# A change to a kernel

A Trainium2 kernel in raw Bass. Each change is traced through the code before it is run; then its result is given, and at the end why.

## The inputs

From the reference program:

~~~python
D_MODEL = 2048
BATCH = 1
SEQ = 512
DEPTH = 2
CHUNK = 64
EPS = 1e-6
NUM_BUCKETS = 32
MAX_DISTANCE = 1024
N_ATTN_HEADS = 16
A_HEADS = N_ATTN_HEADS
A_KV_HEADS = 4
A_HEAD_DIM = D_MODEL // 32
A_WIDTH = A_HEADS * A_HEAD_DIM
A_KV_WIDTH = A_KV_HEADS * A_HEAD_DIM
A_WINDOW = 128
B_HEADS = 4
B_QK_DIM = D_MODEL // 16
B_V_DIM = D_MODEL // 8
B_QK_WIDTH = B_HEADS * B_QK_DIM
B_V_WIDTH = B_HEADS * B_V_DIM
B_CONV = 4
C_HEADS = N_ATTN_HEADS
C_HEAD_DIM = D_MODEL // 16
C_WIDTH = C_HEADS * C_HEAD_DIM
C_LATENT = D_MODEL // 4
C_IDX_HEADS = 8
C_IDX_DIM = D_MODEL // 32
C_TOPK_MAX = 256
C_QUERY_BLOCK = 128
EVEN_WIDTHS = (A_WIDTH, A_KV_WIDTH, A_KV_WIDTH, A_WIDTH,
               B_QK_WIDTH, B_QK_WIDTH, B_V_WIDTH, B_HEADS, B_HEADS, B_V_WIDTH, B_V_WIDTH)
EVEN_IN = sum(EVEN_WIDTHS)
EVEN_OUT = A_WIDTH + B_V_WIDTH
ODD_WIDTHS = (C_WIDTH, C_LATENT, C_IDX_HEADS * C_IDX_DIM, C_IDX_DIM, C_IDX_HEADS, C_WIDTH)
ODD_IN = sum(ODD_WIDTHS)
def setup_inputs(seed: int = 0) -> dict:
    key = jax.random.key(seed)
    ks = jax.random.split(key, 24)
    ne = (DEPTH + 1) // 2
    no = DEPTH // 2
    f32 = jnp.float32
    def nrm(k, shape, scale):
        return jax.random.normal(k, shape, f32) * scale
    def gain(k, shape):
        return 1.0 + 0.02 * jax.random.normal(k, shape, f32)
    return {
        'x': nrm(ks[0], (BATCH, SEQ, D_MODEL), 1.0),
        'rel_bias': nrm(ks[1], (NUM_BUCKETS, N_ATTN_HEADS), 0.3),
        'norm_even': gain(ks[2], (ne, D_MODEL)),
        'w_in_even': nrm(ks[3], (ne, D_MODEL, EVEN_IN), D_MODEL ** -0.5),
        'a_q_norm': gain(ks[4], (ne, A_HEAD_DIM)),
        'a_k_norm': gain(ks[5], (ne, A_HEAD_DIM)),
        'a_sinks': nrm(ks[6], (ne, A_HEADS), 0.5),
        'b_conv_w': nrm(ks[7], (ne, B_CONV, 2 * B_QK_WIDTH), B_CONV ** -0.5),
        'b_conv_b': nrm(ks[8], (ne, 2 * B_QK_WIDTH), 0.02),
        'b_i_bias': nrm(ks[9], (ne, B_HEADS), 0.1),
        'b_f_bias': jnp.linspace(3.0, 6.0, B_HEADS, dtype=f32)[None, :] + nrm(ks[10], (ne, B_HEADS), 0.1),
        'b_out_norm': gain(ks[11], (ne, B_V_WIDTH)),
        'w_out_even': nrm(ks[12], (ne, EVEN_OUT, D_MODEL), EVEN_OUT ** -0.5),
        'norm_odd': gain(ks[13], (no, D_MODEL)),
        'w_in_odd': nrm(ks[14], (no, D_MODEL, ODD_IN), D_MODEL ** -0.5),
        'c_kv_norm': gain(ks[15], (no, C_LATENT)),
        'c_w_uk': nrm(ks[16], (no, C_LATENT, C_HEAD_DIM), C_LATENT ** -0.5),
        'c_w_uv': nrm(ks[17], (no, C_HEADS, C_LATENT, C_HEAD_DIM), C_LATENT ** -0.5),
        'c_q_norm': gain(ks[18], (no, C_HEAD_DIM)),
        'c_k_norm': gain(ks[19], (no, C_HEAD_DIM)),
        'w_out_odd': nrm(ks[20], (no, C_WIDTH, D_MODEL), C_WIDTH ** -0.5),
    }
def setup_inputs(seed=0):
    import zlib
    import numpy as np
    out = dict(_drawn_inputs(seed))
    spreads = {}
    factors = {'norm_even': 4.534,
     'a_q_norm': 8.0,
     'a_k_norm': 8.0,
     'a_sinks': 8.0,
     'b_conv_b': 8.0,
     'b_i_bias': 200.0,
     'b_out_norm': 7.924,
     'norm_odd': 4.739,
     'c_kv_norm': 8.0,
     'c_q_norm': 8.0,
     'c_k_norm': 8.0}
    for name, (base, spread) in spreads.items():
        noise = np.random.default_rng([zlib.crc32(name.encode()), seed]).standard_normal(out[name].shape)
        drawn = base * np.exp(spread * noise) if base else spread * noise
        out[name] = __import__('jax').numpy.asarray(drawn.astype(out[name].dtype))
    for name, factor in factors.items():
        out[name] = (out[name] * factor).astype(out[name].dtype)
    return out
~~~

## The kernel

This version passes the check below. Parts that the changes do not touch are left out, as marked.

~~~python
from contextlib import ExitStack
import numpy as np
import concourse.bass as bass
from concourse import mybir
F32 = mybir.dt.float32
F32R = mybir.dt.float32r
BF16 = mybir.dt.bfloat16
BYTES = {F32: 4, F32R: 4, BF16: 2}
ALU = mybir.AluOpType
ACT = mybir.ActivationFunctionType
AX = mybir.AxisListType.X
P = 128
D = 2048
T = 512
KT = D // P
# ... lines 16 to 21 stand in the diff
M_HEADS, M_QK, M_V = 4, 128, 256
C_HEADS, C_DIM, C_LAT, C_IH, C_ID, TOPK = 16, 128, 512, 8, 64, 128
LT = C_LAT // P
K0 = 0
GATES = 4
A0 = 5
M0 = A0 + 2 * A_PAIRS
E0 = M0 + 8 * M_HEADS
# ... lines 30 to 37 stand in the diff
def _cols(n):
    global NCOL
    NCOL += n
    return NCOL - n
G_EVEN = _cols(KT)
G_ODD = _cols(KT)
G_AQ = _cols(1)
G_AK = _cols(1)
G_LAT = _cols(LT)
G_CQ = _cols(1)
G_CK = _cols(1)
SINKS = _cols(8 * A_PAIRS)
# ... lines 50 to 54 left out
NBUCKET = 32
class Panel:
    def __init__(self, base, j=0, per=0):
        self.n = base + per * j
        self.slot = base % 2
        self.fills = base // 2 + (per // 2) * j + 1
        self.primed = not isinstance(self.n, int) or self.n >= 2
class OwnSteps:
    def __init__(self, eng, sem):
        self.eng, self.sem, self.base, self.k = eng, sem, 0, 0
    def mark(self, ins):
        ins.then_inc(self.sem, 1)
        self.k += 1
    def settle(self):
        self.eng.wait_ge(self.sem, self.base + self.k)
    def link(self, ins):
        self.mark(ins)
        self.settle()
    def enter(self, i, first, per):
        self.start = self.base + self.k
        self.base, self.k, self.per = self.start + (i - first) * per, 0, per
    def leave(self, count):
        assert self.k == self.per, (self.k, self.per)
        self.base, self.k = self.start + count * self.per, 0
# ... lines 79 to 96 left out
EVEN, ODD = Unit(True), Unit(False)
def trunk_program(nc, panels, xT, cols_in, const_src, onehot_in, rel_in, wuk_src, outT):
# ... lines 99 to 107 left out
    def zone(start):
        at = [start]
# ... lines 110 to 115 left out
        place.at = at
# ... lines 117 to 121 left out
    raw = [fixed(f"raw{i}", [P, KT, P]) for i in range(2)]
    wh = [fixed(f"wh{i}", [P, KT, P], F32R) for i in range(2)]
    wl = [fixed(f"wl{i}", [P, KT, P], F32R) for i in range(2)]
# ... lines 125 to 138 left out
    iwt = fixed("iwt", [P, TT, C_IH])
    v8 = fixed("v8", [P, 8])
    region = top[0]
# ... lines 142 to 184 left out
    zm.at[0] = early_end
# ... lines 186 to 196 left out
    zo = zone(region)
    V = zo("V", [P, TT, C_HEADS * C_DIM])
    kk = zo("kk", [P, T])
    q_c = zo("q_c", [P, T])
    zf_c = zo("zf_c", [P, T])
    s_o = zo.at[0]
    S_c = zo("S_c", [P, 1280])
    pt_o = zo.at[0]
# ... lines 205 to 207 left out
    sq_c = zo("sq_c", [P, T])
    mask_c = zo("mask_c", [P, 1280], BF16)
    th_c = os_c
    zq = zone(s_o)
    kfc = zq("kfc", [P, T])
    zq = zone(pt_o)
    ksqc = zq("ksqc", [P, T])
    krc = zq("krc", [P, T])
    zq = zone(region)
# ... lines 217 to 225 stand in the diff
    latf = zx("latf", [P, LT, T])
    sc = zx("sc", [P, 1152])
    wuk = zx("wuk", [P, LT, C_DIM])
    assert zx.at[0] <= xs_at + 4 * KT * T
    zt = zone(region)
# ... lines 231 to 235 left out
    SC_AT = {1: 0, 2: 256, 3: 640}
# ... lines 237 to 239 left out
    ones = const[:, ONES:ONES + P]
# ... lines 241 to 243 left out
    with ExitStack() as ctx:
        B = [ctx.enter_context(nc.psum_tensor(f"B{i}", [P, T], F32)) for i in range(8)]
        def sem(name):
            return ctx.enter_context(nc.semaphore(name))
        raw_in = [sem("raw_in0"), sem("raw_in1")]
        (hi_done, lo_done, mm_done, evac_done, h_hi, h_lo, const_in, tab_in, tab_mm, tab_sb, tab_out, toep_out,
         x_sq, x_ss, ss_mm, ss_rt, setup, identb_ok, rstd_ok) = map(sem, (
             "hi_done lo_done mm_done evac_done h_hi h_lo const_in tab_in tab_mm tab_sb tab_out toep_out "
             "x_sq x_ss ss_mm ss_rt setup identb_ok rstd_ok").split())
        x_in = [sem(f"x_in{i}") for i in range(4)]
        (ksq_ok, kss_mm, krt_ok, kd_ok, vT_mm, vA_ok, gate_f, gate_u, gate_a, acol_mm, acol_ok) = map(sem, (
            "ksq_ok kss_mm krt_ok kd_ok vT_mm vA_ok gate_f gate_u gate_a acol_mm acol_ok").split())
        (sq_ok, qss_mm, rtq_ok, lg_mm, bias_in, negm_ok, sk_ok, p_ok, pt_mm, pt_ok, pv_mm, os_ok, oT_mm, cat_ok,
         th_ok) = map(sem, ("sq_ok qss_mm rtq_ok lg_mm bias_in negm_ok sk_ok p_ok pt_mm pt_ok pv_mm os_ok oT_mm "
                            "cat_ok th_ok").split())
        (m_par, m_conv, m_cth, m_qk, m_bc, m_st, m_T, m_E, m_sel, m_P, m_vT, m_vA, m_gth, m_num, m_h, m_hsq, m_ss,
         m_rtk, m_cat, m_em) = map(sem, ("m_par m_conv m_cth m_qk m_bc m_st m_T m_E m_sel m_P m_vT m_vA m_gth m_num m_h "
                                   "m_hsq m_ss m_rtk m_cat m_em").split())
# ... lines 262 to 271 stand in the diff
        def pt_of(u, j):
            return 4 * j if u.even else 4 * A_PAIRS + ODD.banks * j
        block = ctx.enter_context(nc.Block())
        @block.sync
        def _(sp):
            def load(pn):
                if pn.primed:
                    sp.wait_ge(lo_done, pn.n - 1)
                sp.dma_start(raw[pn.slot][:, :, :].rearrange("p k c -> p (k c)"),
# ... lines 281 to 289 left out
            with sp.Fori(1, NPANEL // 2) as i:
# ... lines 291 to 293 left out
        def _(pool):
# ... lines 295 to 306 left out
            for c in range(1, 4):
                pool.wait_ge(x_sq, c + 1)
                pool.tensor_tensor(ss4[:, :, :], ss4[:, :, :], sq4[:, :, :], ALU.add).then_inc(x_ss, 1)
# ... lines 310 to 322 left out
            with pool.Fori(1, M_HEADS + 1) as made:
                pool.wait_ge(cat_ok, A_PAIRS)
                pool.wait_ge(m_E, made)
                for s in range(TT):
                    blk = E[:, EOFF[s]:EOFF[s] + P]
                    last = pool.affine_select(out=blk, in_=blk, pattern=[[1, P]], compare_op=ALU.is_ge, fill=0.0,
                                              base=0, channel_multiplier=-1)
# ... lines 330 to 337 left out
            def even_out(i, last=False):
                for s in range(2):
                    m = 2 * i + s
                    pool.wait_ge(evac_done, E0 + m + 1)
                    pool.dma_start(x1T[bass.ds(m, 1), :, :].rearrange("a p n -> p (a n)"),
                                   xs[:, bass.ds(m, 1), :].rearrange("p a n -> p (a n)")).then_inc(x1_out, 16)
# ... lines 344 to 346 left out
                    own.link(pool.tensor_tensor(ptmp[:, :], tile, tile, ALU.mult))
                    add = pool.tensor_tensor(ssum[:, :], ssum[:, :], ptmp[:, :], ALU.add)
                    add.then_inc(x1_ss, 1) if last and s else own.link(add)
            with pool.Fori(0, KT // 2 - 1) as i:
# ... lines 351 to 353 left out
            even_out(KT // 2 - 1, last=True)
            pool.wait_ge(x1_out, 16 * KT)
            pool.wait_ge(h_lo, 3 * KT)
            pool.dma_start(wuk[:, :, :], wuk_src).then_inc(wuk_in, 16)
            def load_bias_c(h):
# ... lines 359 to 364 stand in the diff
            pool.wait_ge(pv_mm, A_PAIRS + C_HEADS)
            load_res(x1T, 0, 0)
            load_res(x1T, 1, 1)
            def odd_out(i, last=False):
                for s in range(2):
# ... lines 370 to 375 left out
            with pool.Fori(0, KT // 2 - 1) as i:
# ... lines 377 to 381 left out
        def _(pe):
            def mm(out, lhsT, rhs, start=True, stop=True):
                return nc.tensor.matmul(out, lhsT, rhs, start=start, stop=stop)
            def main_panel(pn, conv=None, between=None):
                pe.wait_ge(lo_done, pn.n + 1)
                if pn.primed:
                    pe.wait_ge(evac_done, pn.n - 1)
                acc, w1, w2 = B[pn.slot], wh[pn.slot], wl[pn.slot]
                for k in range(KT):
                    if between and k in between:
                        between[k]()
                    if conv is not None:
                        pe.wait_ge(h_lo, KT * conv + k + 1)
                    mm(acc[:, :], w1[:, k, :], hh[:, k, :], k == 0, False)
                    mm(acc[:, :], w1[:, k, :], hl[:, k, :], False, False)
                    last = mm(acc[:, :], w2[:, k, :], hh[:, k, :], False, k == KT - 1)
                last.then_inc(mm_done, 1)
# ... lines 399 to 403 left out
            def logits(u, j):
                q, sq, k = (None, sq_a, kd) if u.even else (q_c, sq_c, kk)
                pe.wait_ge(sq_ok, u_of(u, j) + 1)
# ... lines 407 to 411 left out
                for b, t, h, w, bank, c, _ in u.blocks:
                    dst = B[bank][:, c:c + w]
# ... lines 414 to 418 left out
                    else:
                        mm(dst, q_c[:, t * P:(t + 1) * P], kk[:, 0:w], True, False)
                        mask = mask_c[:, ODD.blocks[t][6]:ODD.blocks[t][6] + w]
                    last = mm(dst, identb[:, :], mask, False, True)
                last.then_inc(lg_mm, 1)
            def transpose_weights(u, j):
                S = S_a if u.even else S_c
                pe.wait_ge(p_ok, u_of(u, j) + 1)
                n = len(u.pv)
                for i, (b, s, _) in enumerate(u.pv):
                    last = nc.tensor.transpose(B[2 + i // 4][:, (i % 4) * P:(i % 4 + 1) * P], S[:, s:s + P], ident)
                    if i % 4 == 3 or i == n - 1:
                        last.then_inc(pt_mm, 1)
            def weighted_values(u, j):
                PT, n = PT_a if u.even else PT_c, len(u.pv)
                for i, (b, _, vt) in enumerate(u.pv):
                    if i % 4 == 0:
                        pe.wait_ge(pt_ok, pt_of(u, j) + i // 4 + 1)
                    if u.even:
                        rhs = vA[:, vt, bass.ds((j // 2) * A_DIM, A_DIM)]
                    else:
                        rhs = V[:, vt, bass.ds(j * C_DIM, C_DIM)]
# ... lines 441 to 446 stand in the diff
            pe.wait_ge(const_in, 32)
            pe.wait_ge(tab_in, 32)
            mm(B[2][0:16, 0:512], rel_sb[:, :], once[:, 0:512])
            mm(B[3][0:16, 0:NREL - 512], rel_sb[:, :], once[:, 512:NREL]).then_inc(tab_mm, 1)
            def sum_squares():
                pe.wait_ge(x_ss, 3)
                for k in range(4):
                    last = mm(B[7][:, :], ones, ss4[:, k, :], k == 0, k == 3)
                last.then_inc(ss_mm, 1)
            main_panel(Panel(0), conv=0)
            main_panel(Panel(1), between={8: sum_squares})
            main_panel(Panel(2))
            for p in range(2):
                if p:
                    main_panel(Panel(3))
                pe.wait_ge(ksq_ok, p + 1)
                mm(B[2 + p][:, :], block1, ksq[p][:, :]).then_inc(kss_mm, 1)
            pe.wait_ge(evac_done, 3)
            transpose4(B[4], vf[0]).then_inc(vT_mm, 1)
            main_panel(Panel(4))
            pe.wait_ge(evac_done, 4)
            transpose4(B[5], vf[1]).then_inc(vT_mm, 1)
            def gate_columns():
                pe.wait_ge(gate_a, 1)
                for t in range(TT):
                    last = nc.tensor.transpose(B[7][:, 4 * t:4 * t + 4], ga[:, t * P:(t + 1) * P], ident[0:4, 0:4])
                last.then_inc(acol_mm, 1)
            main_panel(Panel(5))
            main_panel(Panel(6), between={8: gate_columns})
            pe.wait_ge(kd_ok, 2)
            pe.wait_ge(setup, 1)
            pe.wait_ge(identb_ok, 1)
# ... lines 479 to 500 stand in the diff
                    pe.wait_ge(gate_a, 2)
                mm(B[5][:, :], selcur[:, :], rows[:, 0, :])
                mm(B[6][:, :], selcur[:, :], rows[:, 1, :]).then_inc(m_bc, 1)
                pe.wait_ge(m_qk, 2 * h + 2)
                for s, (bank, c) in enumerate([(2, 0), (3, 0), (4, 0), (3, 384)]):
                    last = mm(B[bank][:, c:c + T - s * P], ks[:, s * P:(s + 1) * P], qs[:, s * P:T])
                last.then_inc(m_st, 1)
                main_panel(pn[3])
                if first:
                    pe.wait_ge(cat_ok, A_PAIRS)
                pe.wait_ge(evac_done, pn[2].n + 1)
                transpose4(B[7], mvf[0]).then_inc(m_vT, 1)
                main_panel(pn[4])
# ... lines 514 to 516 left out
                main_panel(pn[5])
# ... lines 518 to 532 left out
                main_panel(pn[7], between={2: head_squares})
            head(0, first=True)
            with pe.Fori(1, M_HEADS) as h:
                head(h)
            main_panel(Panel(E0), conv=1)
            main_panel(Panel(E0 + 1))
            with pe.Fori(1, KT // 2) as i:
                main_panel(Panel(E0, i, 2))
                main_panel(Panel(E0 + 1, i, 2))
            main_panel(Panel(IKW), conv=2)
            pe.wait_ge(x1_ss, 1)
            mm(B[7][:, :], ones, ssum[:, :]).then_inc(ss_mm, 1)
            main_panel(Panel(IKW + 1))
            main_panel(Panel(IKW + 2))
            pe.wait_ge(evac_done, IKW + 1)
            pe.wait_ge(ss_rt, 2)
            for t in range(TT):
                last = nc.tensor.transpose(B[7][:, C_IH * t:C_IH * (t + 1)], iwf[:, t * P:(t + 1) * P],
                                           ident[0:C_IH, 0:C_IH])
            last.then_inc(iw_mm, 1)
# ... lines 553 to 579 stand in the diff
                if g == 0:
                    pe.wait_ge(latl_ok, LT)
                    pe.wait_ge(evac_done, U0)
                    pe.wait_ge(rl_ok, 3 * C_IH)
                if g >= 2:
                    pe.wait_ge(evac_done, pn.n - 1)
                w1 = wh[pn.slot][:, :, :].rearrange("p (c a) n -> p c (a n)", c=LT)
                w2 = wl[pn.slot][:, :, :].rearrange("p (c a) n -> p c (a n)", c=LT)
                for t in range(TT):
                    dst = B[4 * (g % 2) + t][:, :]
                    tok = slice(t * P, (t + 1) * P)
                    for c in range(LT):
                        mm(dst, lath[:, c, tok], w1[:, c, :], c == 0, False)
                        mm(dst, lath[:, c, tok], w2[:, c, :], False, False)
                        last = mm(dst, latl[:, c, tok], w1[:, c, :], False, c == LT - 1)
                last.then_inc(mm_done, 1)
            pe.wait_ge(wuk_in, 16)
            pe.wait_ge(evac_done, U0 + 3)
# ... lines 598 to 608 stand in the diff
            with pe.Fori(1, C_HEADS) as j:
                unit(ODD, O0, j)
            main_panel(Panel(F0), conv=3, between={
                13: lambda: transpose_weights(ODD, C_HEADS - 1),
                14: lambda: weighted_values(ODD, C_HEADS - 1),
                15: lambda: outputs(ODD, C_HEADS - 1)})
            main_panel(Panel(F0 + 1))
            with pe.Fori(1, KT // 2) as i:
                main_panel(Panel(F0, i, 2))
                main_panel(Panel(F0 + 1, i, 2))
        @block.scalar
        def _(act):
            own = OwnSteps(act, act_own)
            A = nc.scalar.activation
            def split_hi(pn):
                act.wait_ge(raw_in[pn.slot], 16 * pn.fills)
                if pn.primed:
                    act.wait_ge(mm_done, pn.n - 1)
                A(wh[pn.slot][:, :, :], raw[pn.slot][:, :, :], ACT.Copy).then_inc(hi_done, 1)
            def act_hi(k, gain=None):
                A(hh[:, k, :], xs[:, k, :], ACT.Copy, scale=col(gain + k) if gain is not None else 1.0)\
                    .then_inc(h_hi, 1)
# ... lines 631 to 636 stand in the diff
                    A(sq_a[0:64, :], qm[0:64, 0, :], ACT.Square)
# ... lines 638 to 645 stand in the diff
                    act.wait_ge(pt_mm, pt_of(u, j) + i + 1)
                    w = min(T, P * len(u.pv) - i * T)
                    A(PT[:, i * T:i * T + w], B[2 + i][:, 0:w], ACT.Copy).then_inc(pt_ok, 1)
            def after_z(u, j, last=False):
                base = (A0 if u.even else O0) + 1
# ... lines 651 to 654 left out
                if not last:
                    split_hi(Panel(base + 2, j, 2))
                else:
                    for k in range(KT - 1):
                        act.wait_ge(cat_ok, A_PAIRS + k + 1)
                        act_hi(k)
                act.wait_ge(evac_done, Panel(base, j, 2).n + 1)
# ... lines 662 to 672 left out
            for c in range(4):
# ... lines 674 to 678 left out
                A((sq4 if c else ss4)[:, :, :], xs[:, 4 * c:4 * c + 4, :], ACT.Square).then_inc(x_sq, 1)
# ... lines 680 to 688 left out
            for p in range(2):
                split_hi(Panel(2 + p))
                act.wait_ge(evac_done, p + 1)
                A(ksq[p][:, :], kf[p][:, :], ACT.Square).then_inc(ksq_ok, 1)
# ... lines 693 to 705 left out
            A(gu[:, :], gu[:, :], ACT.Ln, bias=ones[0:4, 0:1]).then_inc(gate_u, 1)
# ... lines 707 to 714 left out
            def head(h, first=False, last=False):
                pn = [Panel(M0 + u, h, 8) for u in range(10)]
                def ahead(u):
                    act.wait_ge(mm_done, pn[u].n + 1)
                    split_hi(pn[u + 2])
# ... lines 720 to 785 left out
            def ahead(n):
                act.wait_ge(mm_done, n + 1)
                split_hi(Panel(n + 2))
            act.wait_ge(ss_mm, 2)
            A(rt_tmp[:, :], B[7][:, :], ACT.Sqrt, bias=epsc[:, :], scale=1.0 / D).then_inc(ss_rt, 1)
            for n in range(IKW, IKW + 3):
                ahead(n)
            act.wait_ge(iw_mm, 1)
            A(iwt[:, :, :].rearrange("p t h -> p (t h)"), B[7][:, 0:TT * C_IH], ACT.Copy,
              scale=float(C_IH) ** -0.5).then_inc(iw_ok, 1)
            for n in range(IKW + 3, CKV):
                ahead(n)
            done = 0
            def relu_scores(t):
# ... lines 800 to 829 stand in the diff
            with act.Fori(1, C_HEADS - 1) as j:
                after_q(ODD, j)
                after_z(ODD, j)
            after_q(ODD, C_HEADS - 1)
            after_z(ODD, C_HEADS - 1, last=True)
            move_blocks(ODD, C_HEADS - 1)
            act.wait_ge(cat_ok, A_PAIRS + KT)
            act_hi(KT - 1)
            split_hi(Panel(F0 + 1))
            with act.Fori(0, KT // 2 - 1) as i:
# ... lines 840 to 843 left out
        def _(dve):
            own = OwnSteps(dve, dve_own)
            V_ = nc.vector
            def split_lo(pn):
                dve.wait_ge(hi_done, pn.n + 1)
                V_.tensor_tensor(wl[pn.slot][:, :, :], raw[pn.slot][:, :, :], wh[pn.slot][:, :, :].bitcast(F32),
                                 ALU.subtract).then_inc(lo_done, 1)
            def evac(pn, out, rows_=slice(0, P), out_rows=None):
                dve.wait_ge(mm_done, pn.n + 1)
                return V_.tensor_tensor(out, B[pn.slot][rows_, :], rstd[rows_, :], ALU.mult)
            def act_lo(k, phase, gain=None):
                dve.wait_ge(h_hi, KT * phase + k + 1)
                hi = hh[:, k, :].bitcast(F32)
                if gain is None:
                    ins = V_.tensor_tensor(hl[:, k, :], xs[:, k, :], hi, ALU.subtract)
                else:
                    ins = V_.scalar_tensor_tensor(hl[:, k, :], xs[:, k, :], col(gain + k), hi, ALU.mult, ALU.subtract)
                ins.then_inc(h_lo, 1)
            def after_q(u, j, first=False):
                base = A0 if u.even else O0
                pn = Panel(base, j, 2)
                if u.even:
                    evac(pn, qm[0:64, 0, :], slice(0, 64))
                    evac(pn, qm[64:128, 1, :], slice(64, 128)).then_inc(evac_done, 1)
                else:
                    evac(pn, q_c[:, :]).then_inc(evac_done, 1)
                split_lo(Panel(base + 2, j, 2))
                if not first:
                    normalise(u, j - 1)
            def normalise(u, j):
                n, OS = u.nb, os_a if u.even else os_c
                dve.wait_ge(p_ok, u_of(u, j) + 1)
                tot = sums
                if u.even:
                    own.link(V_.tensor_tensor(esink[:, 0:n], sums[:, 0:n], esink[:, 0:n], ALU.add))
                    tot = esink
                own.link(V_.reciprocal(rinv[:, 0:n], tot[:, 0:n]))
                dve.wait_ge(pv_mm, u_of(u, j) + 1)
                V_.tensor_tensor(OS[:, :].rearrange("p (b d) -> p b d", b=n),
                                 B[6][:, :].rearrange("p (b d) -> p b d", b=n),
                                 rinv[:, 0:n].unsqueeze(2).to_broadcast([P, n, u.ow]), ALU.mult).then_inc(os_ok, 1)
            def gate_out(u, j):
                dve.wait_ge(oT_mm, u_of(u, j) + 1)
                V_.scalar_tensor_tensor(xs[:, bass.ds(j, 1), :].rearrange("p a n -> p (a n)"), B[7][:, :], 0.5,
                                        (sz_a if u.even else zf_c)[:, :], ALU.mult, ALU.mult).then_inc(cat_ok, 1)
            def after_z(u, j, first=False, last=False):
                base = (A0 if u.even else O0) + 1
# ... lines 891 to 897 left out
                evac(Panel(base, j, 2), zf[:, :]).then_inc(evac_done, 1)
# ... lines 899 to 909 left out
                if u.even:
# ... lines 911 to 915 left out
                    V_.tensor_tensor(sink_arg[:, :], negm[:, :], ns, ALU.subtract).then_inc(sk_ok, 1)
# ... lines 917 to 940 left out
            for p in range(2):
                evac(Panel(p), kf[p][:, :]).then_inc(evac_done, 1)
                split_lo(Panel(2 + p))
            for p in range(2):
                evac(Panel(2 + p), vf[p][:, :]).then_inc(evac_done, 1)
# ... lines 946 to 957 left out
            evac(Panel(GATES), gf[:, :], slice(32, 36)).then_inc(evac_done, 1)
# ... lines 959 to 962 left out
            V_.tensor_scalar(gf[:, :], gf[:, :], cols[0:4, F_BIAS:F_BIAS + 1], None, ALU.add).then_inc(gate_f, 1)
# ... lines 964 to 967 left out
            V_.tensor_tensor(ga[:, :], gi[:, :], gb[:, :], ALU.subtract).then_inc(gate_a, 1)
            dve.wait_ge(gate_a, 1)
            own.link(V_.tensor_tensor_scan(rows[:, 0, :], ga[:, :], ga[:, :], 0.0, ALU.max, ALU.max))
            V_.tensor_tensor(rows[:, 1, :], gb[:, :], rows[:, 0, :], ALU.add).then_inc(gate_a, 1)
            after_q(EVEN, 0, first=True)
            dve.wait_ge(acol_mm, 1)
            after_z(EVEN, 0, first=True)
            with dve.Fori(1, A_PAIRS) as j:
                own.enter(j, 1, EVEN_STEPS)
                after_q(EVEN, j)
                after_z(EVEN, j)
            own.leave(A_PAIRS - 1)
            def head(h, first=False, last=False):
                pn = [Panel(M0 + u, h, 8) for u in range(10)]
                if first:
                    dve.wait_ge(acol_ok, 1)
                own.mark(V_.tensor_copy(hp[:, :], cols[:, bass.ds(M_PAR + 12 * h, 12)]))
                own.mark(V_.tensor_copy(acur[:, :], acol[:, bass.ds(TT * h, TT)]))
                V_.tensor_copy(selcur[:, :], const[0:4, bass.ds(SEL + P * h, P)]).then_inc(m_par, 1)
                if first:
                    own.mark(V_.memset(cx[:, 0:3], 0.0))
                own.settle()
# ... lines 990 to 997 stand in the diff
                    for tap in range(3):
                        ins = V_.scalar_tensor_tensor(cy[:, :], cx[:, tap:tap + T], hp[:, 4 * u + tap:4 * u + tap + 1],
                                                      cy[:, :], ALU.mult, ALU.add)
# ... lines 1001 to 1006 stand in the diff
                for s in range(TT):
                    ins = V_.tensor_scalar(Tm[:, EOFF[s]:EOFF[s] + T - s * P], B[5][:, s * P:T], acur[:, s:s + 1], 0.0,
                                           ALU.subtract, ALU.max)
                ins.then_inc(m_T, 1)
                evac(pn[3], mvf[1][:, :]).then_inc(evac_done, 1)
                split_lo(pn[5])
                dve.wait_ge(m_st, h + 1)
                dve.wait_ge(m_sel, h + 1)
                for s, (bank, c) in enumerate([(2, 0), (3, 0), (4, 0), (3, 384)]):
                    w = T - s * P
                    e = E[:, EOFF[s]:EOFF[s] + w]
                    ins = V_.scalar_tensor_tensor(e, B[bank][:, c:c + w], 0.25 * float(M_QK) ** -0.5, e,
                                                  ALU.mult, ALU.mult)
                ins.then_inc(m_P, 1)
                for v in range(2):
                    if v:
                        dve.wait_ge(m_gth, 4 * h + 1)
                    evac(pn[4 + v], ogf[:, :]).then_inc(evac_done, 1)
                    split_lo(pn[6 + v])
# ... lines 1026 to 1030 left out
                for w in range(2):
                    ins = V_.tensor_tensor(hn[w][:, :], B[2 + w][:, :], dd[:, :], ALU.mult)
                    own.mark(ins) if w == 0 else ins.then_inc(m_h, 1)
                for v in range(2):
                    if v == 0:
                        dve.wait_ge(m_gth, 4 * h + 2)
                    evac(pn[6 + v], ogf[:, :]).then_inc(evac_done, 1)
# ... lines 1038 to 1052 left out
                    V_.scalar_tensor_tensor(xs[:, bass.ds(A_PAIRS + 2 * h + v, 1), :].rearrange("p a n -> p (a n)"),
                                            hn[v][:, :], 0.25, G[v][:, :], ALU.mult, ALU.mult).then_inc(m_cat, 1)
# ... lines 1055 to 1063 left out
            def even_out(i, last=False):
                for s in range(2):
# ... lines 1066 to 1068 left out
                    V_.tensor_tensor(xs[:, bass.ds(2 * i + s, 1), :].rearrange("p a n -> p (a n)"), B[pn.slot][:, :],
                                     res[s][:, :], ALU.add).then_inc(evac_done, 1)
                    if not (last and s):
                        split_lo(Panel(E0 + 2 + s, i, 2))
            with dve.Fori(0, KT // 2 - 1) as i:
# ... lines 1074 to 1077 left out
            split_lo(Panel(IKW + 1))
            dve.wait_ge(ss_rt, 2)
            V_.reciprocal(rstd[:, :], rt_tmp[:, :]).then_inc(rstd_ok, 1)
            dve.wait_ge(rstd_ok, 1)
            own.mark(evac(Panel(IKW), ik[0:64, :], slice(0, 64)))
            own.mark(evac(Panel(IKW), ik[64:128, :], slice(0, 64)))
            evac(Panel(IKW), iwf[:, :], slice(64, 72)).then_inc(evac_done, 1)
            split_lo(Panel(IKW + 2))
# ... lines 1086 to 1133 stand in the diff
                V_.scalar_tensor_tensor(latf[:, c, :], latf[:, c, :], col(G_LAT + c), latr[:, :], ALU.mult, ALU.mult)\
                    .then_inc(lat_ok, 1)
            for c in range(LT):
# ... lines 1137 to 1158 stand in the diff
                .then_inc(kk_ok, 1)
            after_z(ODD, 0, first=True)
            with dve.Fori(1, C_HEADS - 1) as j:
                own.enter(j, 1, ODD_STEPS)
                after_q(ODD, j)
                after_z(ODD, j)
            own.leave(C_HEADS - 2)
            after_q(ODD, C_HEADS - 1)
            after_z(ODD, C_HEADS - 1, last=True)
            for k in range(6, KT - 1):
                act_lo(k, 3)
            normalise(ODD, C_HEADS - 1)
            gate_out(ODD, C_HEADS - 1)
            act_lo(KT - 1, 3)
            split_lo(Panel(F0 + 1))
            def odd_out(i, last=False):
                for s in range(2):
# ... lines 1176 to 1180 left out
                    V_.tensor_tensor(yt[s][:, :], B[pn.slot][:, :], res[s][:, :], ALU.add).then_inc(evac_done, 1)
# ... lines 1182 to 1190 left out
def buckets():
    rel = np.arange(NREL) - (T - 1)
    half, exact = NBUCKET // 2, NBUCKET // 4
# ... lines 1194 to 1197 left out
def kernel(**inputs):
# ... lines 1199 to 1202 left out
    def columns(w, c, n=P):
        return w[:, c:c + n].reshape(KT, P, n).transpose(1, 0, 2)
    we, wo = a["w_in_even"][0], a["w_in_odd"][0]
    panels = np.zeros((NPANEL, P, KT * P), f32)
    def put(n, block):
        panels[n].reshape(P, KT, P)[:, :, :block.shape[2]] = block
    for i in range(4):
        put(K0 + i, columns(we, 1024 + P * i))
    put(GATES, columns(we, 4608, 4))
    panels[GATES].reshape(P, KT, P)[:, :, 32:36] = columns(we, 4612, 4)
    for j in range(A_PAIRS):
        put(A0 + 2 * j, columns(we, P * j))
        put(A0 + 2 * j + 1, columns(we, 1536 + P * j))
    for h in range(M_HEADS):
        for u, c in enumerate([2560 + P * h, 3072 + P * h, 3584 + 256 * h, 3712 + 256 * h, 4616 + 256 * h,
                               4744 + 256 * h, 5640 + 256 * h, 5768 + 256 * h]):
            put(M0 + 8 * h + u, columns(we, c))
    iq_c = 2048 + 512
    ik_c = iq_c + C_IH * C_ID
    cz_c = ik_c + C_ID + C_IH
    put(IKW, columns(wo, ik_c, C_ID + C_IH))
    for i in range(4):
        put(IQ0 + i, columns(wo, iq_c + P * i))
        put(CKV + i, columns(wo, 2048 + P * i))
# ... lines 1227 to 1233 stand in the diff
        put(F0 + m, columns(a["w_out_odd"][0], P * m))
    cols = np.zeros((P, NCOL), f32)
    cols[:, G_EVEN:G_EVEN + KT] = a["norm_even"][0].reshape(KT, P).T
    cols[:, G_ODD:G_ODD + KT] = a["norm_odd"][0].reshape(KT, P).T
    cols[:, G_AQ] = np.concatenate([a["a_q_norm"][0]] * 2)
    cols[:, G_AK] = np.concatenate([a["a_k_norm"][0]] * 2)
    cols[:, G_LAT:G_LAT + LT] = a["c_kv_norm"][0].reshape(LT, P).T
    cols[:, G_CQ] = a["c_q_norm"][0]
    cols[:, G_CK] = a["c_k_norm"][0]
    sinks = np.broadcast_to(a["a_sinks"][0].reshape(A_PAIRS, 1, 2), (A_PAIRS, TT, 2))
    cols[:, SINKS:SINKS + 8 * A_PAIRS] = sinks.reshape(1, -1)
# ... lines 1245 to 1279 left out
~~~

## The check

Each version is built for the chip and then run in the instruction-level simulator with its race detector on. The run must end, and the outputs must be finite and agree with the reference within bounds. A version can fail by a data race, a semaphore race, a deadlock, NaN or inf, wrong values, a read of memory that it has not written, or a refusal by the build. The simulator fills memory that was never written with NaN and refuses most reads of bytes that still belong to an earlier tile.

## Change 1, to the kernel above

~~~diff
--- before.py
+++ after.py
@@ -16,6 +16,7 @@
 TT = T // P
 EPS = 1e-6
 NEG = -1e30
+UNROLL = 4
 TAKEN = -3e38
 FUTURE = -1e38
 A_DIM, A_PAIRS, A_KV = 64, 8, 4
@@ -30,8 +31,9 @@
 IKW = E0 + KT
 IQ0 = IKW + 1
 CKV = IQ0 + 4
-U0 = CKV + LT
-O0 = U0 + 4
+Q0 = CKV + LT
+U0 = Q0 + 1
+O0 = U0 + 3
 F0 = O0 + 2 * C_HEADS
 NPANEL = F0 + KT
 NCOL = 0
@@ -217,9 +219,10 @@
     iq = zq("iq", [P, TT, T])
     ik = zq("ik", [P, T])
     iwf = zq("iwf", [C_IH, T])
-    rl = [zq(f"rl{i}", [P, T]) for i in range(2)]
+    rl = [zq(f"rl{i}", [P, T]) for i in range(4)]
     latsq = zq("latsq", [P, LT, T])
     latr = zq("latr", [P, T])
+    assert zq.at[0] <= region + 4 * TT * C_HEADS * C_DIM
     zx = zone(xs_at)
     lath = zx("lath", [P, LT, T], F32R)
     latl = zx("latl", [P, LT, T], F32R)
@@ -262,10 +265,12 @@
         res_in = [sem("res_in0"), sem("res_in1")]
         x1_out = sem("x1_out")
         y_out = [sem("y_out0"), sem("y_out1")]
-        (iw_mm, iw_ok, isc_mm, rl_ok, rl_used, lsq_ok, lss_mm, lrt_ok, lat_ok, lath_ok, latl_ok, ck_mm, ckf_ok,
+        (iw_mm, iw_ok, isc_mm, rl_ok, rl_used, rl_used3, lsq_ok, lss_mm, lrt_ok, lat_ok, lath_ok, latl_ok, ck_mm, ckf_ok,
          cksq_ok, ckss_mm, ckrt_ok, kk_ok, mask_ok, x1_ss, wuk_in) = map(sem, (
-             "iw_mm iw_ok isc_mm rl_ok rl_used lsq_ok lss_mm lrt_ok lat_ok lath_ok latl_ok ck_mm ckf_ok "
+             "iw_mm iw_ok isc_mm rl_ok rl_used rl_used3 lsq_ok lss_mm lrt_ok lat_ok lath_ok latl_ok ck_mm ckf_ok "
              "cksq_ok ckss_mm ckrt_ok kk_ok mask_ok x1_ss wuk_in").split())
+        found8 = [sem(f"found8_{r}") for r in range(UNROLL)]
+        taken8 = [sem(f"taken8_{r}") for r in range(UNROLL)]
         dve_own, act_own, pool_own = sem("dve_own"), sem("act_own"), sem("pool_own")
         def u_of(u, j):
             return j if u.even else A_PAIRS + j
@@ -359,6 +364,23 @@
                 pool.dma_start(bias_c[:, 0, :], toep_d[bass.ds(h, 1), :, :].rearrange("a p n -> p (a n)"))\
                     .then_inc(bias_in, 16)
             load_bias_c(0)
+            pool.wait_ge(iw_ok, 1)
+            t = TT - 1
+            dst = sc[:, SC_AT[t]:SC_AT[t] + T]
+            for h in range(C_IH):
+                pool.wait_ge(rl_ok, C_IH * 2 + h + 1)
+                r = rl[h % 4][:, :]
+                if h == 0:
+                    pool.tensor_scalar(dst, r, iwt[:, t, h:h + 1], None, ALU.mult).then_inc(rl_used3, 1)
+                else:
+                    own.link(pool.tensor_scalar(r, r, iwt[:, t, h:h + 1], None, ALU.mult))
+                    pool.tensor_tensor(dst, dst, r, ALU.add).then_inc(rl_used3, 1)
+                pool.wait_ge(rl_used3, h + 1)
+            pool.wait_ge(lo_done, U0)
+            for n in range(U0, O0 + 3):
+                pool.wait_ge(hi_done, n + 1)
+                pool.tensor_tensor(wl[n % 2][:, :, :], raw[n % 2][:, :, :], wh[n % 2][:, :, :].bitcast(F32),
+                                   ALU.subtract).then_inc(lo_done, 1)
             with pool.Fori(1, C_HEADS) as h:
                 pool.wait_ge(negm_ok, A_PAIRS + h)
                 load_bias_c(h)
@@ -441,6 +463,9 @@
                     last = mm(B[6][:, b * u.ow:(b + 1) * u.ow], PT[:, i * P:(i + 1) * P], rhs,
                               i == 0 or u.pv[i - 1][0] != b, i == n - 1 or u.pv[i + 1][0] != b)
                 last.then_inc(pv_mm, 1)
+            def rest_of_unit(u, j):
+                return {0: lambda: transpose_weights(u, j), 6: lambda: weighted_values(u, j),
+                        12: lambda: outputs(u, j)}
             def outputs(u, j):
                 pe.wait_ge(os_ok, u_of(u, j) + 1)
                 transpose4(B[7], os_a if u.even else os_c).then_inc(oT_mm, 1)
@@ -479,22 +504,16 @@
             pe.wait_ge(vA_ok, 2)
             logits(EVEN, 0)
             def unit(u, base, j):
-                main_panel(Panel(base, j, 2), between={13: lambda: transpose_weights(u, j - 1)})
-                weighted_values(u, j - 1)
-                main_panel(Panel(base + 1, j, 2), between={7: lambda: outputs(u, j - 1)})
+                main_panel(Panel(base, j, 2))
+                main_panel(Panel(base + 1, j, 2), between=rest_of_unit(u, j - 1))
                 logits(u, j)
             pe.wait_ge(acol_ok, 1)
             with pe.Fori(1, A_PAIRS) as j:
                 unit(EVEN, A0, j)
             def head(h, first=False):
                 pn = [Panel(M0 + u, h, 8) for u in range(8)]
-                if first:
-                    main_panel(pn[0], between={13: lambda: transpose_weights(EVEN, A_PAIRS - 1)})
-                    weighted_values(EVEN, A_PAIRS - 1)
-                    main_panel(pn[1], between={7: lambda: outputs(EVEN, A_PAIRS - 1)})
-                else:
-                    main_panel(pn[0])
-                    main_panel(pn[1])
+                main_panel(pn[0])
+                main_panel(pn[1], between=rest_of_unit(EVEN, A_PAIRS - 1) if first else None)
                 main_panel(pn[2])
                 pe.wait_ge(m_par, h + 1)
                 if first:
@@ -553,27 +572,25 @@
             main_panel(Panel(IKW + 3))
             main_panel(Panel(IKW + 4))
             done = 0
-            def index_scores(t):
+            def index_scores(t, half):
                 nonlocal done
                 pe.wait_ge(evac_done, IQ0 + 4)
                 w = P * (t + 1)
-                for h in range(C_IH):
+                for h in range(4 * half, 4 * half + 4):
                     if done >= 4:
                         pe.wait_ge(rl_ok, done - 3)
                     r = slice(64 * (h % 2), 64 * (h % 2) + 64)
                     mm(B[2 + done % 4][:, 0:w], iq[r, h // 2, t * P:(t + 1) * P], ik[r, 0:w]).then_inc(isc_mm, 1)
                     done += 1
-            main_panel(Panel(CKV))
-            index_scores(1)
-            main_panel(Panel(CKV + 1))
-            index_scores(2)
-            main_panel(Panel(CKV + 2))
-            index_scores(3)
+            for c in range(3):
+                main_panel(Panel(CKV + c), between={5: lambda: index_scores(c + 1, 0),
+                                                    11: lambda: index_scores(c + 1, 1)})
             main_panel(Panel(CKV + 3))
             pe.wait_ge(lsq_ok, LT)
             for c in range(LT):
                 last = mm(B[6][:, :], ones, latsq[:, c, :], c == 0, c == LT - 1)
             last.then_inc(lss_mm, 1)
+            main_panel(Panel(Q0))
             for g in range(4):
                 pn = Panel(U0 + g)
                 pe.wait_ge(lo_done, pn.n + 1)
@@ -598,11 +615,11 @@
             for c in range(LT):
                 last = mm(B[2][:, :], wuk[:, c, :], latf[:, c, :], c == 0, c == LT - 1)
             last.then_inc(ck_mm, 1)
-            main_panel(Panel(O0))
-            pe.wait_ge(cksq_ok, 1)
-            mm(B[3][:, :], ones, ksqc[:, :]).then_inc(ckss_mm, 1)
-            main_panel(Panel(O0 + 1))
-            pe.wait_ge(evac_done, O0)
+            def key_squares():
+                pe.wait_ge(cksq_ok, 1)
+                mm(B[3][:, :], ones, ksqc[:, :]).then_inc(ckss_mm, 1)
+            main_panel(Panel(O0 + 1), between={6: key_squares})
+            pe.wait_ge(evac_done, O0 + 1)
             pe.wait_ge(kk_ok, 1)
             pe.wait_ge(mask_ok, 1)
             logits(ODD, 0)
@@ -631,6 +648,8 @@
             def after_q(u, j, first=False, lookahead=True):
                 pn = Panel(A0 if u.even else O0, j, 2)
                 act.wait_ge(mm_done, pn.n + 1)
+                if not first:
+                    move_blocks(u, j - 1)
                 split_hi(Panel((A0 if u.even else O0) + 2, j, 2))
                 act.wait_ge(evac_done, pn.n + 1)
                 if u.even:
@@ -638,8 +657,6 @@
                     A(sq_a[64:128, :], qm[64:128, 1, :], ACT.Square).then_inc(sq_ok, 1)
                 else:
                     A(sq_c[:, :], q_c[:, :], ACT.Square).then_inc(sq_ok, 1)
-                if not first:
-                    move_blocks(u, j - 1)
             def move_blocks(u, j):
                 PT = PT_a if u.even else PT_c
                 for i in range(u.banks):
@@ -800,30 +817,37 @@
                 nonlocal done
                 for h in range(C_IH):
                     act.wait_ge(isc_mm, done + 1)
-                    if done >= 2:
-                        act.wait_ge(rl_used, done - 1)
-                    A(rl[done % 2][:, 0:P * (t + 1)], B[2 + done % 4][:, 0:P * (t + 1)], ACT.Relu,
+                    if done >= 2 * C_IH + 4:
+                        act.wait_ge(rl_used3, h - 3)
+                    elif done >= 4:
+                        act.wait_ge(rl_used, done - 3)
+                    A(rl[done % 4][:, 0:P * (t + 1)], B[2 + done % 4][:, 0:P * (t + 1)], ACT.Relu,
                       scale=float(C_ID) ** -0.5).then_inc(rl_ok, 1)
                     done += 1
+            relu_scores(1)
             for c in range(LT):
                 ahead(CKV + c)
                 act.wait_ge(evac_done, CKV + c + 1)
                 A(latsq[:, c, :], latf[:, c, :], ACT.Square).then_inc(lsq_ok, 1)
-                if c < 3:
-                    relu_scores(c + 1)
+                if c < 2:
+                    relu_scores(c + 2)
             act.wait_ge(lss_mm, 1)
             A(latr[:, :], B[6][:, :], ACT.Sqrt, bias=epsc[:, :], scale=1.0 / C_LAT).then_inc(lrt_ok, 1)
             for c in range(LT):
                 act.wait_ge(lat_ok, c + 1)
                 A(lath[:, c, :], latf[:, c, :], ACT.Copy).then_inc(lath_ok, 1)
+            ahead(Q0)
+            act.wait_ge(evac_done, Q0 + 1)
+            A(sq_c[:, :], q_c[:, :], ACT.Square).then_inc(sq_ok, 1)
             for g in range(4):
                 ahead(U0 + g)
+                if g == 0:
+                    act.wait_ge(rl_used3, C_IH)
                 for t in range(TT):
                     ins = A(V[:, t, g * T:(g + 1) * T], B[4 * (g % 2) + t][:, :], ACT.Copy)
                 ins.then_inc(evac_done, 1)
             act.wait_ge(ckf_ok, 1)
             A(ksqc[:, :], kfc[:, :], ACT.Square).then_inc(cksq_ok, 1)
-            after_q(ODD, 0, first=True)
             act.wait_ge(ckss_mm, 1)
             A(krc[:, :], B[3][:, :], ACT.Sqrt, bias=epsc[:, :], scale=1.0 / C_DIM).then_inc(ckrt_ok, 1)
             after_z(ODD, 0)
@@ -990,8 +1014,8 @@
                 for u, dst in ((0, qs), (1, ks)):
                     evac(pn[u], cx[:, 3:3 + T]).then_inc(evac_done, 1)
                     split_lo(pn[u + 2])
-                    if first:
-                        normalise(EVEN, A_PAIRS - 1) if u == 0 else gate_out(EVEN, A_PAIRS - 1)
+                    if first and u == 1:
+                        gate_out(EVEN, A_PAIRS - 1)
                     dve.wait_ge(evac_done, pn[u].n + 1)
                     own.link(V_.tensor_scalar(cy[:, :], cx[:, 3:3 + T], hp[:, 4 * u + 3:4 * u + 4],
                                               hp[:, 8 + u:9 + u], ALU.mult, ALU.add))
@@ -1001,6 +1025,8 @@
                         own.link(ins) if tap < 2 else ins.then_inc(m_conv, 1)
                     dve.wait_ge(m_cth, 2 * h + u + 1)
                     V_.scalar_tensor_tensor(dst[:, :], cth[:, :], 1.0, cy[:, :], ALU.add, ALU.mult).then_inc(m_qk, 1)
+                    if first and u == 0:
+                        normalise(EVEN, A_PAIRS - 1)
                 evac(pn[2], mvf[0][:, :]).then_inc(evac_done, 1)
                 split_lo(pn[4])
                 dve.wait_ge(m_bc, h + 1)
@@ -1086,48 +1112,59 @@
             for p in range(4):
                 evac(Panel(IQ0 + p), iq[:, p, :]).then_inc(evac_done, 1)
                 split_lo(Panel(IQ0 + p + 2))
-            dve.wait_ge(iw_ok, 1)
-            done = 0
             def add_scores(t):
-                nonlocal done
                 w, at = P * (t + 1), SC_AT[t]
                 dst = sc[:, at:at + w]
                 for h in range(C_IH):
+                    done = C_IH * (t - 1) + h
                     dve.wait_ge(rl_ok, done + 1)
-                    src = rl[done % 2][:, 0:w]
+                    src = rl[done % 4][:, 0:w]
                     if h == 0:
                         V_.tensor_scalar(dst, src, iwt[:, t, h:h + 1], None, ALU.mult).then_inc(rl_used, 1)
                     else:
                         V_.scalar_tensor_tensor(dst, src, iwt[:, t, h:h + 1], dst, ALU.mult, ALU.add)\
                             .then_inc(rl_used, 1)
-                    done += 1
-                    dve.wait_ge(rl_used, done)
-                own.link(V_.memset(sc[0:64, at + w - 64:at + w], FUTURE))
+                    dve.wait_ge(rl_used, done + 1)
             def take(t, rounds):
                 w, at = P * (t + 1), SC_AT[t]
                 dst = sc[:, at:at + w]
-                first = own.base + own.k + 1
-                with dve.Fori(first, first + 2 * rounds, 2) as found:
-                    V_.max(v8[:, :], dst).then_inc(dve_own, 1)
-                    dve.wait_ge(rl_used, C_IH * t)
-                    dve.wait_ge(dve_own, found)
-                    V_.match_replace(dst, v8[:, :], dst, TAKEN).then_inc(dve_own, 1)
-                    dve.wait_ge(dve_own, found + 1)
-                own.k += 2 * rounds
+                nonlocal bodies
+                own.settle()
+                with dve.Fori(bodies + 1, bodies + 1 + rounds // UNROLL) as n:
+                    for r in range(UNROLL):
+                        if r:
+                            dve.wait_ge(*scored[t])
+                            dve.wait_ge(taken8[r - 1], n)
+                        V_.max(v8[:, :], dst).then_inc(found8[r], 1)
+                        dve.wait_ge(*scored[t])
+                        dve.wait_ge(found8[r], n)
+                        V_.match_replace(dst, v8[:, :], dst, TAKEN).then_inc(taken8[r], 1)
+                    dve.wait_ge(taken8[UNROLL - 1], n)
+                bodies += rounds // UNROLL
+            bodies = 0
+            scored = {1: (rl_used, C_IH), 2: (rl_used, 2 * C_IH), 3: (rl_used3, C_IH)}
+            def hide_future(t):
+                end = SC_AT[t] + P * (t + 1)
+                dve.wait_ge(*scored[t])
+                own.link(V_.memset(sc[0:64, end - 64:end], FUTURE))
             def make_mask(t):
                 w, at = P * (t + 1), SC_AT[t]
                 c = ODD.blocks[t][6]
                 return V_.tensor_scalar(mask_c[:, c:c + w], sc[:, at:at + w], TAKEN * 0.9, NEG, ALU.is_gt, ALU.mult)
+            dve.wait_ge(iw_ok, 1)
             for c in range(LT):
                 if c == 0:
                     dve.wait_ge(x1_out, 16 * KT)
                     dve.wait_ge(h_lo, 3 * KT)
                 evac(Panel(CKV + c), latf[:, c, :]).then_inc(evac_done, 1)
-                split_lo(Panel(CKV + c + 2))
                 if c < 3:
+                    split_lo(Panel(CKV + c + 2))
+                if c < 2:
                     add_scores(c + 1)
-                for t, r in [[], [(1, 10)], [(1, 6)], [(2, 6)]][c]:
-                    take(t, r)
+                    hide_future(c + 1)
+                if c < 3:
+                    take(1 + c // 2, 8)
+            take(2, 4)
             dve.wait_ge(lrt_ok, 1)
             own.link(V_.reciprocal(latr[:, :], latr[:, :]))
             for c in range(LT):
@@ -1137,22 +1174,20 @@
                 dve.wait_ge(lath_ok, c + 1)
                 V_.tensor_tensor(latl[:, c, :], latf[:, c, :], lath[:, c, :].bitcast(F32), ALU.subtract)\
                     .then_inc(latl_ok, 1)
-            rounds = [[(2, 10)], [(3, 6)], [(3, 6)], [(3, 4)]]
-            for g in range(4):
-                for t, r in rounds[g]:
-                    take(t, r)
-                split_lo(Panel(U0 + g + 2))
-                if g == 3:
-                    dve.wait_ge(ck_mm, 1)
-                    V_.tensor_copy(kfc[:, :], B[2][:, :]).then_inc(ckf_ok, 1)
-            dve.wait_ge(evac_done, O0)
+            evac(Panel(Q0), q_c[:, :]).then_inc(evac_done, 1)
+            take(2, 4)
+            hide_future(3)
+            take(3, 16)
+            dve.wait_ge(ck_mm, 1)
+            V_.tensor_copy(kfc[:, :], B[2][:, :]).then_inc(ckf_ok, 1)
+            dve.wait_ge(evac_done, O0 + 1)
+            dve.wait_ge(lo_done, O0 + 3)
             own.mark(V_.memset(mask_c[:, 0:P], 0.0))
             own.settle()
             own.mark(V_.memset(mask_c[0:64, 64:128], NEG))
             for t in range(1, TT):
                 ins = make_mask(t)
                 own.mark(ins) if t < TT - 1 else ins.then_inc(mask_ok, 1)
-            after_q(ODD, 0, first=True)
             dve.wait_ge(ckrt_ok, 1)
             own.link(V_.reciprocal(krc[:, :], krc[:, :]))
             V_.scalar_tensor_tensor(kk[:, :], kfc[:, :], kgain[:, 1:2], krc[:, :], ALU.mult, ALU.mult)\
@@ -1227,7 +1262,7 @@
         uv = a["c_w_uv"][0][4 * i:4 * i + 4].reshape(4, LT, P, C_DIM)
         panels[U0 + i] = uv.transpose(2, 1, 0, 3).reshape(P, KT * P)
     for h in range(C_HEADS):
-        put(O0 + 2 * h, columns(wo, P * h))
+        put(O0 + 2 * h if h else Q0, columns(wo, P * h))
         put(O0 + 2 * h + 1, columns(wo, cz_c + P * h))
     for m in range(KT):
         put(E0 + m, columns(a["w_out_even"][0], P * m))
~~~

### Trace

**Step 1. Hunks in order.**
- Constants: `UNROLL = 4`; Q0 = 78, U0 = 79, O0 = 82, F0 = 114 (CKV = 74, IQ0 = 70, IKW = 69).
- `zq`: `rl` grows from 2 to 4 buffers; a space assert is added.
- Semaphores: `rl_used3`, `found8[4]`, `taken8[4]`.
- Pool: token-block-3 score accumulation into `sc`, then low splits for panels 79 to 84.
- PE: `rest_of_unit` puts transposes, values and outputs at k = 0, 6, 12 of the second panel; `head` likewise.
- PE: index scores are interleaved at k = 5 and 11 of panels CKV..CKV+2; `main_panel(Panel(Q0))` is added; O0's query panel is removed; `key_squares` runs inside panel 83.
- ACT: `move_blocks` moves ahead of `split_hi` in `after_q`; `relu_scores` gets new waits and `relu_scores(1)` moves before the CKV loop; Q0 is squared early; a V guard is added.
- DVE: last even `normalise` moved; `add_scores`, `take`, `hide_future`, Q0 evacuation, mask waits.
- Host: head 0's query panel is stored at Q0.

**Step 2. Panel numbering.** U0+3 = 82 = O0, so the query panel of head 0 must be absent there. `put(O0 + 2 * h if h else Q0, ...)` sends it to 78, and h = 1 goes to 84. Panel 83 is `O0 + 1`. No number collides and none is missing, and `NPANEL` is unchanged.

**Step 3. Space in `zq`.** iq 8 KiB, ik 2, iwf 2, rl 4×2 = 8, latsq 8, latr 2: 30 KiB = 30720 bytes. V is 4·4·2048 = 32768 bytes, so the assert holds. `kk` and `q_c` lie after V, clear of these buffers.

**Step 4. Even units on PE.** Can `move_blocks` before `split_hi` stall? For j = 1, ACT in `after_q` waits `pt_mm`, made at k = 0 of the second panel. That panel's high part came from `after_z(j-1)`, whose `split_hi(Panel(base + 2, j, 2))` is earlier on ACT. `weighted_values` at k = 6 gets `pt_ok` from ACT; `outputs` at k = 12 waits `os_ok`, which DVE gives after `split_lo`, whose `hi_done` follows `move_blocks`. The order is acyclic in the printed lines. For the last pair, ACT's part of `head` is in left-out lines, so it stays undecided.

**Step 5. Index scores on PE.** Do the lambdas catch a wrong c? They are called inside the same trip's `main_panel`, so c is current. In panel 74, k = 5 issues done = 0..3 with no wait on `rl_ok`; k = 11 issues done = 4..7, waiting `rl_ok` 1..4. Banks 2..5 are apart from the accumulators B[0] and B[1], and each bank is reused only after its relu. ACT can give `rl_ok` 1..4 without any `rl_used`, so PE finishes panel 74 and `mm_done` reaches 75.

**Step 6. ACT around `relu_scores(1)`.** Which high splits exist before it? `for n in range(IKW, IKW + 3): ahead(n)` splits 71, 72, 73. `for n in range(IKW + 3, CKV): ahead(n)` runs n = 72, 73 and splits 74, 75. Each split increments `hi_done` once, so it stands at 76. Now comes `relu_scores(1)`:
- h = 0..3: done = 0..3, no `rl_used` wait; `rl_ok` becomes 4.
- h = 4: done = 4, `elif done >= 4: act.wait_ge(rl_used, done - 3)`, a wait for `rl_used` ≥ 1.

Panel 76 is split only by `ahead(CKV + c)` at c = 0, which follows `relu_scores(1)` in ACT's stream.

**Step 7. DVE at the same place.** Who raises `rl_used` to 1? Only `add_scores(1)`. DVE's stream before it: the p loop's `split_lo(Panel(IQ0 + p + 2))` ends at panel 75, which needs `hi_done` 76 and is met. Then `iw_ok` is awaited, which ACT gave earlier. At c = 0, `evac(Panel(CKV + c), ...)` waits `mm_done` 75, met in Step 5. Next `split_lo(Panel(CKV + c + 2))` is panel 76, and `dve.wait_ge(hi_done, pn.n + 1)` asks for 77. Only after that does `add_scores(c + 1)` run.

So DVE waits for `hi_done` 77, which ACT makes after `relu_scores(1)`; ACT waits at done = 4 for `rl_used` 1, which DVE makes after `split_lo` of panel 76. Can another engine break this? Pool's new code adds to `rl_used3`, not `rl_used`, and never to `hi_done`. Pool itself waits for `rl_ok` 17, and PE for `lo_done` of panel 76. In the old order ACT called `ahead(CKV)` first and the relus afterwards, so the split came before any wait on `rl_used`. With four `rl` buffers and eight heads, the fifth relu must always wait. The cycle does not depend on timing.

**Step 8. The other ring waits.** For done = 16..19 ACT waits `rl_used` 13..16, matching DVE's sixteen uses. For done = 20..23 it waits `rl_used3` 1..4, matching Pool's use of the same slots, since (16+h)%4 = h%4. Pool's in-place product is followed by `own.link` before the add. These close.

**Step 9. Low splits moved to Pool.** DVE splits 76, 77, 78; Pool waits `lo_done` 79 and then does 79..84, each behind `hi_done` n+1. ACT's high split of n had waited `mm_done` n−1, so `wl[n % 2]` is free. DVE resumes at 85 after `dve.wait_ge(lo_done, O0 + 3)` = 85, so increments from two engines do not mix.

**Step 10. V, `take` and key squares.** ACT waits `rl_used3` 8 before V overwrites `rl`; PE's `latl_ok` wait covers latr and latsq. In `take`, rounds of 8, 4, 4 and 16 divide by 4. Block 1 gets 8+8 = 16 rounds, block 2 gets 8+4+4 = 16, block 3 gets 16: 128 values each, matching TOPK. The per-r semaphores count one per body, with `n` running from bodies+1. B[3] for `key_squares` was a bank of g = 2, evacuated behind `evac_done` 82. Nothing here fails earlier.

**Step 11. Weighing.** The numbering, space, slot ring and split hand-over hold. The only fault found is the ACT/DVE cycle at panel 76: ACT at the fifth relu of block 1, DVE at the low split ahead of its first score add. It is met on every schedule, after the even layer has run and before any odd output. The even-head lines left out could add a stall of the same kind. The forecast is a deadlock.

Verdict before the run: it deadlocks (chance of passing: 3 in 100).

### Result

The version deadlocked.

~~~text
DeadlockException: Deadlock detected!
simulate(): machine quiescent with 44 timeline(s) still parked — deadlock:
  core 0 I-2664: parked on SemWait { wait: SyncWait { sync_type: semaphore, id: 179, ant_name: Some("rl_ok"), wait_mode: sem_ge_imm, wait_value: Some(5), wait_reg: None }, receive_overhead_ns: 29 }
  core 0 I-348: parked on SemWait { wait: SyncWait { sync_type: semaphore, id: 179, ant_name: Some("rl_ok"), wait_mode: sem_ge_imm, wait_value: Some(17), wait_reg: None }, receive_overhead_ns: 35 }
~~~

## Trying a fix

Steps 6 and 7 found it. The parked wait for `rl_ok` 5 fits PE at done = 8 in panel 75, and `rl_ok` 17 is Pool's first. Swapping only ACT's calls would starve PE in panel 74, so DVE must score before each low split, c = 1 included.

~~~diff
--- before.py
+++ after.py
@@ -1158,10 +1158,9 @@
                     dve.wait_ge(h_lo, 3 * KT)
                 evac(Panel(CKV + c), latf[:, c, :]).then_inc(evac_done, 1)
-                if c < 3:
-                    split_lo(Panel(CKV + c + 2))
                 if c < 2:
                     add_scores(c + 1)
                     hide_future(c + 1)
                 if c < 3:
+                    split_lo(Panel(CKV + c + 2))
                     take(1 + c // 2, 8)
             take(2, 4)
~~~

ACT reaches `rl_ok` 4 and 12 unaided, which lets panels 74 and 75 finish; DVE then evacuates, scores, and frees the later relus, so `hi_done` 77 and 78 follow. Block 3 uses `rl_used` 13 to 16 and Pool's `rl_used3`. No count or address changes. The risk is a race or wrong value later in the odd layer, which the failed run never reached; the counts recounted there close. Chance of passing: 82 in 100.

The patched version passed the check.

The pass shows that the waits close at c = 0 and c = 1; no run tested either alone, and the patched version was not run on a chip. It cures the fault, giving up the low splits of panels 76 and 77 ahead of the scoring. "DVE must score" is too strong: ACT could call `ahead` after each block's fourth relu. Nor is `rl_ok` 12 reached "unaided": relus 8 to 11 need `rl_used` 5 to 8.

## Why change 1 failed

A ring of four buffers lets a producer run four uses ahead. Past that, nothing that the consumer needs before its first release may stand behind the producer's next wait.

Before the change, ACT made each high split ahead of the relus of that trip, so DVE's low split never depended on an `rl_used` count that DVE had still to give. At c = 1 the split stood behind `relu_scores(1)`, whose `rl_used` waits `add_scores(1)` had already met.

The rule applies a second time at c = 1. In the failing order, `relu_scores(2)` at `done` = 12 waits for `rl_used` 9, which `add_scores(2)` gives. DVE would wait before it for `hi_done` 78, which `ahead(CKV + 1)` makes only after those relus. Scoring ahead of the first low split alone would leave this cycle.

The deciding rule comes from the code: each wait's only producer stands behind the other wait in its engine's stream. A chip running these waits would hang too (not run). The Trainium skill's page "Debugging Trainium Hangs" lists unsatisfiable semaphore waits as a cause of hangs.

The trace in hindsight. The forecast was right; steps 6 and 7 decided it.

One clause of step 7 is false: "PE for `lo_done` of panel 76". PE can start panel 75, whose `lo_done` 76 is met, and stops inside it at k = 5. The cycle is unaffected. Step 11 missed a fault when it said that the slot ring holds and that the cycle at panel 76 is the only one: a second cycle of the same kind stands behind it at panel 77. Step 8 checked the ring waits only from `done` = 16.

Step 4 left the last even pair undecided because ACT's part of `head` is not printed. The patched version passed with that code unchanged, so it does not deadlock in the simulator. The same pass covers the checks of steps 8 and 9.

To carry over. When a producer's block is moved ahead of a loop, run it past its buffer count, and check that the consumer's first release does not stand behind something the producer issues only after that block. Then repeat the check for each later trip.
